# A change to a kernel

A Trainium2 kernel in raw Bass. Each change is traced through the code before it is run; then its result is given, and at the end why.

## The inputs

From the reference program:

~~~python
D_MODEL = 1024
BATCH = 1
SEQ = 1024
DEPTH = 1
CHUNK = 64
NORM_EPS = 1e-6
HG_HEADS = 4
HG_DK = 128
HG_DV = 128
HG_KEY = HG_HEADS * HG_DK
HG_VAL = HG_HEADS * HG_DV
GLA_HEADS = 4
GLA_DK = 64
GLA_DV = 128
GLA_KEY = GLA_HEADS * GLA_DK
GLA_VAL = GLA_HEADS * GLA_DV
GLA_RANK = 16
GLA_TAU = 16.0
ML_HEADS = 4
ML_DK = 64
ML_DV = 128
ML_KEY = ML_HEADS * ML_DK
ML_VAL = ML_HEADS * ML_DV
CONV_K = 4
D_MIX = HG_VAL + GLA_VAL + ML_VAL
SEGMENTS = (
    ("hg_q", HG_KEY), ("hg_f", HG_KEY), ("hg_i", HG_VAL), ("hg_z", HG_VAL),
    ("gla_q", GLA_KEY), ("gla_k", GLA_KEY), ("gla_v", GLA_VAL), ("gla_a", GLA_RANK), ("gla_z", GLA_VAL),
    ("ml_q", ML_KEY), ("ml_k", ML_KEY), ("ml_v", ML_VAL), ("ml_i", ML_HEADS), ("ml_f", ML_HEADS),
    ("ml_o", ML_VAL), ("ml_z", ML_VAL),
)
N_IN = (3 * HG_KEY + HG_VAL) - HG_KEY + HG_VAL + (2 * GLA_KEY + 2 * GLA_VAL + GLA_RANK) + (2 * ML_KEY + 3 * ML_VAL + 2 * ML_HEADS)
_first_inputs = first_inputs
RET_HEADS = 4
def setup_inputs(seed=0):
    out = dict(first_inputs(seed))
    for name, value in second_inputs(seed + 1).items():
        if name != "x":
            out[name + "_2"] = value
    for name, value in third_inputs(seed + 2).items():
        if name != "x":
            out[name + "_3"] = value
    return out
def setup_inputs(seed=0):
    import zlib
    import numpy as np
    out = dict(_drawn_inputs(seed))
    spreads = {}
    factors = {}
    for name, (base, spread) in spreads.items():
        noise = np.random.default_rng([zlib.crc32(name.encode()), seed]).standard_normal(out[name].shape)
        drawn = base * np.exp(spread * noise) if base else spread * noise
        out[name] = jnp.asarray(drawn.astype(out[name].dtype))
    for name, factor in factors.items():
        out[name] = (out[name] * factor).astype(out[name].dtype)
    return out
~~~

## The kernel

This version passes the check below. Parts that the changes do not touch are left out, as marked.

~~~python
from contextlib import ExitStack
import numpy as np
import concourse.bass as bass
from concourse import mybir
from concourse.alu_op_type import AluOpType as ALU
ACT = mybir.ActivationFunctionType
F32 = mybir.dt.float32
F32R = mybir.dt.float32r
U32 = mybir.dt.uint32
P = 128
T = 1024
D = 1024
KD = D // P
C = 128
NCH = T // C
NORM_EPS = 1e-6
# ... lines 17 to 19 left out
    at, out = 0, {}
# ... lines 21 to 25 left out
    def __init__(self, eng, sem, base=0):
        self.eng, self.sem, self.base, self.k = eng, sem, base, 0
# ... lines 28 to 40 left out
def flat(ap):
    return ap.rearrange("p a t -> p (a t)")
def chunks(ap, n=NCH):
    return ap.rearrange("p (c t) -> p c t", c=n)
class Stage:
# ... lines 46 to 55 left out
        Stage.cleared = []
        Stage.ended = Stage.ended + self.sems
    def sb(self, name, shape, dt=F32):
        return self.ctx.enter_context(self.nc.sbuf_tensor(f"{self.name}_{name}", shape, dt, side=self.side))
    def sem(self, name):
        self.sems.append(self.nc.alloc_semaphore(f"{self.name}_{name}"))
        return self.sems[-1]
    def block(self):
        block = self.ctx.enter_context(self.nc.Block())
        @block.gpsimd
        def _(pool):
            for s in Stage.ended:
                pool.sem_clear(s)
            Stage.cleared, Stage.ended = Stage.cleared + Stage.ended, []
        return block
class Core:
    pass
def pair(core, n):
    return core.ps[:, n * T:(n + 1) * T]
class TokenScales:
    def __init__(self, core, st, g1, g2, x, parked, park):
        self.core, self.g1, self.g2, self.x, self.parked, self.park = core, g1, g2, x, parked, park
        self.acc, self.sq = st.sb("acc", [P, 2, T]), st.sb("sq", [P, 2, T])
        self.last, self.var = st.sb("last", [P, 2]), st.sb("var", [P, 2, NCH])
        self.sums = pair(core, 2)[:, 0:2 * NCH].rearrange("p (n c) -> p n c", n=2)
        self.rest = pair(core, 2)[:, 512:512 + 2 * NCH].rearrange("p (c n) -> p c n", n=2)
        self.gains_step, self.squared, self.summed, self.totalled, self.var_step, self.var_ready, self.rooted = (
            st.sem(n) for n in ("gains_step", "squared", "summed", "totalled", "var_step", "var_ready", "rooted"))
# ... lines 84 to 88 left out
    def gains(self, dve):
        core = self.core
# ... lines 91 to 96 left out
    def square(self, act, e, added):
        act.wait_ge(added, e + 1)
        if e >= 3:
            act.wait_ge(self.summed, e - 1)
        dst = self.sq[:, e % 2, :] if e else self.acc[:, 0, :]
        act.activation(dst, self.x[:, e, :], ACT.Square).then_inc(self.squared, 1)
    def sum(self, dve, e):
        g, sq, acc = self.core.gains[:, 0, e:e + 1], self.sq[:, e % 2, :], self.acc
# ... lines 105 to 112 left out
    def add_up(self, pe):
        pe.wait_ge(self.summed, KD - 1)
# ... lines 115 to 118 left out
        ins.then_inc(self.totalled, 1)
        pe.wait_ge(self.squared, KD)
        for c in range(NCH):
            ins = pe.matmul(self.rest[:, c, :], self.sq[:, (KD - 1) % 2, c * C:c * C + C], self.last[:, :],
                            start=True, stop=True)
        ins.then_inc(self.totalled, 1)
    def root(self, act):
        act.wait_ge(self.var_ready, 1)
        act.activation(self.var[:, :, :], self.var[:, :, :], ACT.Sqrt).then_inc(self.rooted, 1)
    def invert(self, dve):
        var, step = self.var, Chain(dve, self.var_step)
        dve.wait_ge(self.totalled, 1)
        step(dve.tensor_copy(var[:, :, :], self.sums))
        dve.wait_ge(self.totalled, 2)
        step(dve.scalar_tensor_tensor(var[:, 0, :], var[:, 0, :], NORM_EPS, self.rest[:, :, 0], ALU.add, ALU.add))
        step(dve.scalar_tensor_tensor(var[:, 1, :], var[:, 0, :], NORM_EPS, var[:, 1, :], ALU.mult, ALU.add))
# ... lines 135 to 141 stand in the diff
        spread_ready, spread_done, normed, rounded, even_cut, odd_cut, side_loaded = (st.sem(n) for n in (
            "spread_ready", "spread_done", "normed", "rounded", "even_cut", "odd_cut", "side_loaded"))
        scale = pair(core, 1)
        cut = (even_cut, odd_cut)
        def cut_h(eng, k):
            eng.wait_ge(rounded, k + 1)
            eng.tensor_tensor(halves[1][:, k, :], h[:, k % ring, :], halves[0][:, k, :], ALU.subtract).then_inc(cut[k % 2], 1)
# ... lines 149 to 155 stand in the diff
            for k in range(KD if park is not None else 0):
# ... lines 157 to 169 stand in the diff
            for half in range(2):
# ... lines 171 to 177 stand in the diff
                act.wait_ge(normed, k + 1)
                act.activation(halves[0][:, k, :], h[:, k % ring, :], ACT.Copy).then_inc(rounded, 1)
        @block.vector
        def _(dve):
            spread_tokens(dve, diag[:, :, :], core.ident[:, :], core.scales[:, 1, :]).then_inc(spread_ready, 1)
            dve.wait_ge(spread_done, 1)
# ... lines 184 to 190 stand in the diff
class Residual:
    def __init__(self, core, st, x, gain):
        self.core, self.x, self.gain, self.diag, self.scale = core, x, gain, st.sb("diag", [P, NCH, C]), pair(core, 2)
        self.spread_ready, self.spread_done = st.sem("spread_ready"), st.sem("spread_done")
    def spread(self, dve):
        spread_tokens(dve, self.diag[:, :, :], self.core.ident[:, :], self.core.scales[:, 0, :]).then_inc(self.spread_ready, 1)
    def multiply(self, pe):
        pe.wait_ge(self.spread_ready, 1)
        for half in range(2):
            ins = pe.matmul(self.scale[:, half * 512:half * 512 + 512], self.core.ones[:, :],
                            flat(self.diag[:, half * NCH // 2:(half + 1) * NCH // 2, :]), start=True, stop=True)
        ins.then_inc(self.spread_done, 1)
    def apply(self, dve, k):
        if k == 0:
            dve.wait_ge(self.spread_done, 1)
        x = self.x[:, k, :]
        dve.scalar_tensor_tensor(x, x, self.core.col(self.gain, k), self.scale, ALU.mult, ALU.mult)
def places(dram, n, first=0):
    return [(dram, first + i, n) for i in range(n)]
def load_input(core, x_dram):
    nc = core.nc
    ring = 4
    with Stage(nc, "ldx") as st:
        xin, squares = st.sb("xin", [P, ring, D]), st.sb("squares", [P, D])
        sums = st.sb("sums", [P, NCH])
        loaded = [st.sem(f"x_loaded{s}") for s in range(ring)]
        turned, kept, cleared, squared, rooted = (st.sem(n) for n in ("turned", "kept", "cleared", "squared", "rooted"))
        block = st.block()
        @block.sync
        def _(sp):
            for c in range(NCH):
                if c >= ring:
                    sp.wait_ge(turned, c + 1 - ring)
                    sp.wait_ge(squared, c + 1 - ring)
                sp.dma_start(xin[:, c % ring, :], x_dram[c * P:(c + 1) * P, :]).then_inc(loaded[c % ring], 16)
        @block.tensor
        def _(pe):
            for c in range(NCH):
                pe.wait_ge(loaded[c % ring], 16 * (c // ring + 1))
                if c >= ring:
                    pe.wait_ge(kept, c + 1 - ring)
                for k in range(KD):
                    ins = pe.transpose(pair(core, c % ring)[:, k * P:(k + 1) * P],
                                       xin[:, c % ring, k * P:(k + 1) * P], core.ident[:, :])
                ins.then_inc(turned, 1)
        @block.scalar
        def _(act):
            act.wait_ge(cleared, 1)
            for c in range(NCH):
                act.wait_ge(loaded[c % ring], 16 * (c // ring + 1))
                if c:
                    act.wait_ge(squared, c)
                act.activation(squares[:, :], xin[:, c % ring, :], ACT.Square, accum_out=sums[:, c:c + 1]).then_inc(squared, 1)
            act.wait_ge(squared, NCH)
            act.activation(sums[:, :], sums[:, :], ACT.Sqrt, scale=1.0 / D, bias=core.const(NORM_EPS)).then_inc(rooted, 1)
        @block.vector
        def _(dve):
            dve.memset(sums[:, :], 0.0).then_inc(cleared, 1)
            dve.tensor_copy(core.gains[:, 1, :], core.cols[:, core.index["norm_w"]:core.index["norm_w"] + KD])
            for c in range(NCH):
                dve.wait_ge(turned, c + 1)
                dve.tensor_copy(core.xT[:, :, c * C:(c + 1) * C], chunks(pair(core, c % ring))).then_inc(kept, 1)
            dve.wait_ge(rooted, 1)
# ... lines 254 to 331 stand in the diff
        self.wt, self.y_hi, self.y_lo = wt, y_hi, y_lo
        self.w = st.sb("w", [P, self.RING, D])
        self.w_hi, self.w_lo = (st.sb(n, [P, self.RING, D], F32R) for n in ("w_hi", "w_lo"))
        self.loaded = [st.sem(f"w_loaded{s}") for s in range(self.RING)]
        self.rounded, self.cut, self.done, self.passed = (st.sem(n) for n in ("w_rounded", "w_cut", "w_done", "w_passed"))
    def load(self, sp, k, u=0, per=0):
        fixed = isinstance(u, int)
        if not fixed or k >= self.RING:
            sp.wait_ge(self.cut, u * per + (k + 1 - self.RING))
        at = (u * per + k) * P if fixed else sp.snap(u * (per * P) + k * P)
        src = self.wt[at:at + P, :] if fixed else self.wt[bass.ds(at, P), :]
        sp.dma_start(self.w[:, k % self.RING, :], src).then_inc(self.loaded[k % self.RING], 16)
    def cut_tile(self, pool, k, u=0, per=0):
        s = k % self.RING
        w, hi, lo = self.w[:, s, :], self.w_hi[:, s, :], self.w_lo[:, s, :]
        if not isinstance(u, int) or k >= self.RING:
            pool.wait_ge(self.done, u * (4 * per) + 4 * (k + 1 - self.RING))
        wait_alone(pool, self.loaded[s], u * (16 * per // self.RING) + 16 * (k // self.RING + 1), self.passed)
        pool.tensor_copy(hi, w).then_inc(self.rounded, 1)
        pool.wait_ge(self.rounded, u * per + (k + 1))
        pool.tensor_tensor(lo, w, hi, ALU.subtract).then_inc(self.cut, 1)
# ... lines 353 to 369 left out
    def passes(self, s, halves, nk=KD, part=0):
        y_hi, y_lo = halves
        for half in range(2):
# ... lines 373 to 379 left out
    def multiply_part(self, pe, out, k, part, halves, y_cut=None):
        nk = KD // 2
        for n, (half, ky, t, w, y, start, stop) in enumerate(self.passes(k % self.RING, halves, nk, part)):
# ... lines 383 to 390 left out
        for n, (part, (half, _, t, w, y, start, stop)) in enumerate(todo):
# ... lines 392 to 400 left out
    def multiply(self, pe, out, k, u=0, per=0, begin=0, end=48, free=None, y_cut=None, halves=None):
        for n, (half, ky, t, w, y, start, stop) in enumerate(self.passes(k % self.RING, halves or (self.y_hi, self.y_lo))):
# ... lines 403 to 417 left out
class Fill:
    def __init__(self, core, st, stream, pair_n, base, before, kinds, places, ring=2):
        self.core, self.stream, self.out, self.slots = core, stream, pair(core, pair_n), 2 * ring
        self.n, self.first, self.per = len(kinds), base + before, before + len(kinds)
        self.kinds, self.places = kinds, places
        self.sb = st.sb("fill_out", [P, 2 * ring, 512])
# ... lines 424 to 434 left out
    def keep(self, act, u, n):
        i, half, s = n // 2, n % 2, n % self.slots
        (func, bias), (park, first, stride) = self.kinds[i], self.places[i]
# ... lines 438 to 442 left out
        at = act.snap(u * (stride * P) + first * P)
        act.wait_ge(self.kept, u * (2 * self.n) + (n + 3))
        act.dma_start(park[bass.ds(at, P), t], self.sb[:, s, :]).then_inc(self.stored[s], 16)
# ... lines 446 to 451 left out
def joined_projection(core, name, stream, base, halves, gates, first, others, dst, back, gain):
    with Stage(core.nc, name) as st:
        sg, first_other, second_other = (st.sb(n, [P, 2, T]) for n in ("sg", "rw", "sb"))
        loaded = [st.sem("loaded0"), st.sem("loaded1")]
        added, gated, g_ready, joined, back_loaded = (st.sem(n) for n in ("added", "gated", "g_ready", "joined", "back_loaded"))
        residual = Residual(core, st, back[0], gain)
        block = st.block()
        @block.sync
        def _(sp):
            for e in range(KD):
                s = e % 2
                if e >= 2:
                    sp.wait_ge(added, e - 1)
# ... lines 465 to 482 stand in the diff
                if e == 1:
                    residual.multiply(pe)
        @block.scalar
        def _(act):
            for e in range(KD):
                act.wait_ge(loaded[e % 2], 48 * (e // 2) + 48)
                act.activation(sg[:, e % 2, :], sg[:, e % 2, :], ACT.Sigmoid).then_inc(g_ready, 1)
# ... lines 490 to 506 left out
def store_output(core, src, out_dram):
    ring = 4
    with Stage(core.nc, "out") as st:
# ... lines 510 to 513 left out
        block = st.block()
        def scale(c):
# ... lines 516 to 521 left out
        def _(pe):
            for c in range(NCH):
                if c >= ring:
                    pe.wait_ge(scaled[c % 2], (c - ring) // 2 + 1)
                for k in range(KD):
                    ins = pe.transpose(pair(core, c % ring)[:, k * P:(k + 1) * P],
                                       src[:, k, c * C:(c + 1) * C], core.ident[:, :])
                ins.then_inc(turned, 1)
        @block.vector
        def _(dve):
            for c in range(0, NCH, 2):
                wait(dve, c)
                dve.tensor_scalar(rows[:, c % ring, :], pair(core, c % ring), scale(c), None, ALU.mult).then_inc(scaled[0], 1)
        @block.scalar
        def _(act):
            for c in range(1, NCH, 2):
                wait(act, c)
                act.activation(rows[:, c % ring, :], pair(core, c % ring), ACT.Copy, scale=scale(c)).then_inc(scaled[1], 1)
        @block.sync
        def _(sp):
            for c in range(NCH):
                sp.wait_ge(scaled[c % 2], c // 2 + 1)
                sp.dma_start(out_dram[c * P:(c + 1) * P, :], rows[:, c % ring, :]).then_inc(stored[c % ring], 16)
            for s in range(ring):
                sp.wait_ge(stored[s], 16 * (NCH // ring))
# ... lines 547 to 568 left out
class Gates:
    H = 4
    def __init__(self, core, st, stream, w_a2, gl, rows_dram, room, scratch):
        self.core, self.stream, self.w_a2, self.gl, self.rows_dram = core, stream, w_a2, gl, rows_dram
        H = self.H
# ... lines 574 to 583 left out
    def load(self, sp):
        sp.dma_start(self.wa2[64:80, :], self.w_a2).then_inc(self.a2_loaded, 16)
    def multiply(self, pe):
        pe.wait_ge(self.a2_loaded, 16)
        pe.wait_ge(self.a_kept, 1)
        pe.wait_ge(self.read, 1)
        for n in range(2):
            for half in range(2):
                t = slice(half * 512, half * 512 + 512)
                ins = pe.matmul(self.out[n][:, t], self.wa2[64:80, n * P:n * P + P], self.aT[:, t], start=True, stop=True)
            ins.then_inc(self.logit_done, 1)
    def activate(self, act):
        core, step = self.core, Chain(act, self.act_step)
# ... lines 597 to 599 left out
        step(act.activation(self.mag, self.mag, ACT.Exp, scale=-1.0))
        act.activation(self.mag, self.mag, ACT.Ln, bias=1.0).then_inc(self.softened, 1)
# ... lines 602 to 609 left out
        act.activation(self.m, self.m, ACT.Exp, scale=-1.0)
# ... lines 611 to 615 left out
    def combine(self, dve, freed):
        core, gl, H = self.core, self.gl, self.H
# ... lines 618 to 625 left out
        for n in range(2):
            dve.wait_ge(self.logit_done, n + 1)
            bias = core.col("gla_b_a2", n)
# ... lines 629 to 650 left out
def hg_branch(core, stream, d, gl, level_mask, fill_kinds, fill_places, parts, y, room):
    units, order = 4, ["f", "q", "v", "z"]
    nt, NE, base = len(order), LEVELS + 1, 1
# ... lines 654 to 657 left out
    with Stage(core.nc, "hg") as st:
# ... lines 659 to 664 left out
        ktok, sq, vT = qs[:, 0, :], qs[:, 1, :], att
# ... lines 666 to 669 left out
        A, B = [pair(core, 0), pair(core, 1)], pair(core, 2)
# ... lines 671 to 673 left out
        block = st.block()
# ... lines 675 to 677 left out
        def _(sp):
            gates.load(sp)
            sp.dma_start(flat(level_mask), d["c_level_mask"]).then_inc(S["mask_loaded"], 16)
            stream.load(sp, 2)
            stream.load_units(sp, base, per, units)
        @block.gpsimd
        def _(pool):
            stream.cut_units(pool, base, per, units)
# ... lines 686 to 747 left out
            act.sem_inc(S["rooted"], 1)
# ... lines 749 to 786 left out
        def _(dve):
# ... lines 788 to 801 left out
            def keep(n, u):
                wait_alone(dve, S["level_done"], u * (LEVELS + 1) + (n + 1), S["passed"])
                src, dst = chunks(A[n % 2]), chunks(att[:, :])
# ... lines 805 to 854 left out
def gla_branch(core, stream, base, source, gl, level_mask, fill_kinds, fill_places, parts, y):
    units, nsub, NE = 2, 2, LEVELS + 1
# ... lines 857 to 859 left out
    with Stage(core.nc, "gla") as st:
# ... lines 861 to 867 left out
        ktok, sq, vT = qs[:, 0, :], qs[:, 1, :], att
# ... lines 869 to 872 left out
        A, B = [pair(core, 0), pair(core, 1)], pair(core, 2)
        def rows(sub):
            return slice(sub * 64, sub * 64 + 64)
        block = st.block()
# ... lines 877 to 894 left out
        def _(pool):
            stream.cut_units(pool, base, fill.n, units)
# ... lines 897 to 1059 left out
def stream_projection(core, name, stream, base, y, back, dst, halves=None, border=None, gained=None):
    with Stage(core.nc, name) as st:
        y_rounded, y_cut, added, back_loaded = (st.sem(n) for n in ("y_rounded", "y_cut", "added", "back_loaded"))
        out = [pair(core, 0), pair(core, 1)]
        halves = halves or (stream.y_hi, stream.y_lo)
        scales = TokenScales(core, st, *border) if border else None
        block = st.block()
        @block.sync
        def _(sp):
            for k in range(KD if back is not None else 0):
                sp.wait_ge(y_cut, k + 1)
                sp.dma_start(dst[:, k, :], back[k * P:(k + 1) * P, :]).then_inc(back_loaded, 16)
            for k in range(2, KD):
                stream.load(sp, base + k)
            for e in range(KD if border else 0):
                scales.store(sp, e, added)
        @block.gpsimd
        def _(pool):
            for k in range(KD - 1):
                stream.cut_tile(pool, base + 1 + k)
        @block.tensor
        def _(pe):
            for e in range(KD):
                if e >= 2:
                    pe.wait_ge(added, e - 1)
                stream.multiply(pe, out[e % 2], base + e, halves=halves, y_cut=y_cut if e == 0 else None)
            if border:
                scales.add_up(pe)
# ... lines 1088 to 1115 left out
def mlstm_branch(core, stream, base, source, rows_dram, x_park, y, x, y_ml):
    units, nsub, H = 2, 2, 4
# ... lines 1118 to 1121 left out
    with Stage(core.nc, "ml") as st:
# ... lines 1123 to 1131 left out
        state, diag = st.sb("state", [P, NCH, P]), st.sb("diag", [P, NCH, C])
        nstate, small = st.sb("nstate", [P, NCH]), st.sb("small", [P, 2, nsub * NCH])
        sq, vT, ktok = brep, att, flat(state[:, :, :])
# ... lines 1135 to 1138 left out
        A, B, F = [pair(core, 0), pair(core, 1)], pair(core, 2), pair(core, 3)
# ... lines 1140 to 1142 left out
        block = st.block()
# ... lines 1144 to 1178 left out
        def _(pool):
            for k in range(KD):
                pool.wait_ge(S["y_rounded"], k + 1)
                pool.tensor_tensor(stream.y_lo[:, k, :], y[:, k, :], stream.y_hi[:, k, :], ALU.subtract).then_inc(S["y_cut"], 1)
            for n in range(KD):
                stream.cut_tile(pool, base + stream.RING - 1 + n)
# ... lines 1185 to 1277 left out
            dve.sem_inc(S["added"], 2)
# ... lines 1279 to 1285 left out
                dve.tensor_tensor(x[:, i, t], F[:, t], x[:, i, t], ALU.add).then_inc(S["added"], 1)
# ... lines 1287 to 1378 left out
        y_rounded, y_cut, added = (st.sem(n) for n in ("y_rounded", "y_cut", "added"))
        out = [pair(core, 0), pair(core, 1)]
        halves = (stream.y_hi, stream.y_lo)
        scales = TokenScales(core, st, *border)
        block = st.block()
        @block.sync
        def _(sp):
            for n in range(2, KD // 2):
                stream.load(sp, base + n)
            for e in range(KD):
                scales.store(sp, e, added)
        @block.gpsimd
        def _(pool):
            for n in range(1, KD // 2):
                stream.cut_tile(pool, base + n)
        @block.tensor
        def _(pe):
            for e in range(KD):
                if e >= 2:
                    pe.wait_ge(added, e - 1)
                stream.multiply_part(pe, out[e % 2], base + e // 2, e % 2, halves, y_cut=y_cut if e == 0 else None)
            scales.add_up(pe)
        @block.scalar
        def _(act):
            for k in range(nk):
                act.activation(halves[0][:, k, :], y[:, k, :], ACT.Copy).then_inc(y_rounded, 1)
            for e in range(KD):
                scales.square(act, e, added)
            scales.root(act)
# ... lines 1408 to 1422 left out
        stream = Stream(st, d["w1"], y_hi, y_lo)
# ... lines 1424 to 1484 left out
def retention_branch(core, stream, d):
    order = ["q0", "q1", "k0", "k1", "v0", "v1", "v2", "v3", "g0", "g1", "g2", "g3"]
    nt, units, NV = len(order), RH, RDV // P
    with Stage(core.nc, "ret") as st:
# ... lines 1489 to 1498 left out
        sq = v[:, :, :, :].rearrange("p c n d -> p (c n d)").rearrange("p (n t) -> p n t", n=NV)
# ... lines 1500 to 1503 left out
        A, B = pair(core, 0), [pair(core, 2), pair(core, 3)]
# ... lines 1505 to 1507 left out
        cut = [8, 24]
        per_chunk_parts = (cut[1] - cut[0]) // NCH
        block = st.block()
        @block.sync
        def _(sp):
            sp.dma_start(rope[:, :, :].rearrange("p a t -> p (a t)"), d["c_rope"]).then_inc(S["tables"], 16)
            sp.dma_start(tab[:, :, :, :].rearrange("p a h t -> p (a h t)"), d["c_ret"]).then_inc(S["tables"], 16)
            stream.load_units(sp, 0, tiles, units)
        @block.gpsimd
        def _(pool):
            stream.cut_units(pool, 1, tiles, units)
# ... lines 1519 to 1675 left out
    ring = len(g_loaded)
    def load(sp, e, added):
        if e >= ring:
            sp.wait_ge(added, e + 1 - ring)
        sp.dma_start(sg[:, e % ring, :], gates[(first + e) * P:(first + e + 1) * P, :]).then_inc(g_loaded[e % ring], 16)
# ... lines 1681 to 1695 left out
        y_rounded, y_cut, gated, added, back_loaded = (st.sem(n) for n in (
            "y_rounded", "y_cut", "gated", "added", "back_loaded"))
        residual = Residual(core, st, back[0], gain)
        load_gate, add = gated_products(core, stream, base, sg, g_loaded, gates, first)
        block = st.block()
# ... lines 1701 to 1714 left out
        def _(pool):
            for e in range(KD):
                stream.cut_tile(pool, base + 1 + e)
        @block.tensor
        def _(pe):
            for e in range(KD):
                if e >= 2:
                    pe.wait_ge(added, e - 1)
                stream.multiply(pe, pair(core, e % 2), base + e, y_cut=y_cut if e == 0 else None)
                if e == 1:
                    residual.multiply(pe)
        @block.scalar
        def _(act):
            for k in range(KD):
                act.activation(stream.y_hi[:, k, :], y[:, k, :], ACT.Copy).then_inc(y_rounded, 1)
# ... lines 1730 to 1741 left out
def convolve(core, dve, pad, acc, u, taken, base, begin=0, end=CW):
# ... lines 1743 to 1757 left out
    nt, ring = 3, 4
# ... lines 1759 to 1764 left out
        (evacuated, gate_stored, padded, multiplied, taken, conv_done, y_rounded, y_cut, gated, added) = (st.sem(n) for n in (
            "evacuated", "gate_stored", "padded", "multiplied", "taken", "conv_done", "y_rounded", "y_cut", "gated", "added"))
        load_gate, add = gated_products(core, stream, base, sg, g_loaded, gates, 0)
# ... lines 1768 to 1770 left out
        block = st.block()
# ... lines 1772 to 1867 left out
        rstd, sq = mean, stage
        load_gate, add = gated_products(core, stream, base, sg, g_loaded, gates, 0)
        block = st.block()
# ... lines 1871 to 1888 left out
        def _(pool):
            for e in range(KD):
                stream.cut_tile(pool, base + 1 + e)
# ... lines 1892 to 1951 left out
        halves = [st.sb(n, [P, KD, T], F32R) for n in ("hi", "lo")]
        stream = Stream(st, d["w2"], *halves)
# ... lines 1954 to 1967 left out
RW_UNIT, SB_UNIT, SSD_TILE, YRS_TILE, YSSD_TILE, O3_TILE = 1, 49, 73, 76, 84, 92
# ... lines 1969 to 1973 left out
    rw, sb = [tile("lo", 0)], []
# ... lines 1975 to 1994 left out
    rw, sb, ssd = (in_tiles(i["w_in_3"][0], t) for t in tile_order_3())
# ... lines 1996 to 2006 left out
def stick_breaking_branch(core, stream, base, y, sb_park, xz_park, gate_park, y_park):
# ... lines 2008 to 2010 left out
    with Stage(core.nc, "sb") as st:
# ... lines 2012 to 2016 left out
        diag = st.sb("diag", [P, 2, C])
# ... lines 2018 to 2030 left out
        def _(sp):
            def load(dst, sem, at):
                src = sb_park[at:at + P, :] if isinstance(at, int) else sb_park[bass.ds(at, P), :]
                sp.dma_start(dst, src).then_inc(sem, 16)
# ... lines 2035 to 2056 left out
        def _(pool):
            stream.cut_units(pool, base, fill.n, units)
# ... lines 2059 to 2169 left out
def ssd_gates(core, stream, base, rows_dram, cols, ct, btok, cb):
    H = SSH
    with Stage(core.nc, "ssdgate") as st:
        pre, bt = st.sb("pre", [P, 2, 3 + T]), st.sb("bt", [P, T])
        raw, mag, dt, cs, ec, de = (st.sb(n, [H, T]) for n in ("raw", "mag", "dt", "cs", "ec", "de"))
# ... lines 2175 to 2181 left out
        def _(sp):
            for n in range(3):
                stream.load(sp, base + stream.RING + n)
            sp.wait_ge(exped, 1)
            sp.dma_start(rows_dram[0:H, :], cs[:, :]).then_inc(stored, 16)
            sp.dma_start(rows_dram[H:2 * H, :], ec[:, :]).then_inc(stored, 16)
            sp.wait_ge(stored, 32)
        @block.gpsimd
        def _(pool):
            for n in range(3):
                stream.cut_tile(pool, base + stream.RING - 1 + n)
# ... lines 2193 to 2265 left out
def ssd_branch(core, stream, base, xz_park, rows_dram, cols, ct, btok, cb, y, y_park, gate_park, out_park):
    units, H = 8, SSH
    colv = cols[:, :].rearrange("p (n c h) -> p n c h", n=3, c=NCH)
    with Stage(core.nc, "ssd") as st:
# ... lines 2270 to 2275 left out
        (pre_set, out_free, conv_done, activated, clamped, expd, att_ready, x_turned, x_ready, update_done, state_ready, out_done,
         z_ready, unit_done, conv_step, dve_step) = (st.sem(n) for n in (
             "pre_set", "out_free", "conv_done", "activated", "clamped", "expd", "att_ready", "x_turned", "x_ready", "update_done",
             "state_ready", "out_done", "z_ready", "unit_done", "conv_step", "dve_step"))
        y_hi, y_lo = (st.sb(n, [P, 4, T], F32R) for n in ("o_hi", "o_lo"))
        raw = (y[:, 4:8, :], st.sb("y_sb", [P, 4, T]))
        sg, ev = st.sb("sg", [P, 2, T]), st.sb("ev", [P, 2, 512])
# ... lines 2283 to 2288 stand in the diff
        heads = [slice(sub * 64, sub * 64 + 64) for sub in range(2)]
# ... lines 2290 to 2295 stand in the diff
            def load_pre(u):
                if u >= 2:
# ... lines 2298 to 2340 left out
            for u in range(units):
# ... lines 2342 to 2349 left out
                if u + 1 < units:
                    stream.load(sp, base + stream.RING + 1 + u)
# ... lines 2352 to 2358 left out
        def _(pool):
            for u in range(units):
                if u % 4 == 0:
                    for k in range(3):
# ... lines 2363 to 2368 stand in the diff
                pe.wait_ge(activated, u + 1)
                for c in range(NCH):
                    s = slice(c * C, c * C + C)
                    ins = pe.transpose(X[:, s], xs[:, u % 2, s], core.ident[:, :])
# ... lines 2373 to 2397 left out
            for u in range(units):
                first = 0 if u == 0 else 16
                fill(u, 0, first)
                update(u)
                fill(u, first, 48)
# ... lines 2403 to 2408 stand in the diff
                act.wait_ge(conv_done, u + 1)
                x = xs[:, u % 2, :]
                act.activation(x, x, ACT.Silu, bias=core.col("ssd_cb", u)).then_inc(activated, 1)
            def clamp(u, sub):
# ... lines 2413 to 2415 left out
                for c in range(NCH):
                    s = slice(c * C, c * C + C)
                    ins = act.activation(att[:, u % 2, sub, s], crep[:, sub, s], ACT.Relu, scale=-1.0,
                                         bias=colv[:, 0, c, u * 2 + sub:u * 2 + sub + 1])
                ins.then_inc(clamped, 1)
            def decays(u):
                act.wait_ge(clamped, 2 * u + 2)
                for sub in range(2):
                    a = att[:, u % 2, sub, :]
                    act.activation(a, a, ACT.Exp, scale=-1.0).then_inc(expd, 1)
            def round_y(b):
                act.wait_ge(y_loaded[b], 64)
                for k in range(4):
                    act.activation(y_hi[:, k, :], raw[b][:, k, :], ACT.Copy).then_inc(y_rounded, 1)
            def keep(u, n):
                half = n % 2
# ... lines 2432 to 2437 stand in the diff
                clamp(0, sub)
            decays(0)
            silu(0)
            round_y(0)
            for u in range(units):
# ... lines 2443 to 2452 left out
                keep(u, 3)
                if u == 3:
# ... lines 2455 to 2460 stand in the diff
            def convolve(u):
                x, taps = xs[:, u % 2, :], Chain(dve, conv_step, 3 * u)
                dve.wait_ge(loaded[u % 2], 16 * (u // 2) + 16)
                if u >= 2:
                    dve.wait_ge(unit_done, u - 1)
                taps(dve.tensor_scalar(x, pre[:, u % 2, 0:T], core.col("ssd_cw0", u), None, ALU.mult))
                for j in range(1, 4):
                    ins = dve.scalar_tensor_tensor(x, pre[:, u % 2, j:j + T], core.col(f"ssd_cw{j}", u), x, ALU.mult, ALU.add)
# ... lines 2469 to 2541 left out
                if u == 3:
                    cut_last(1)
# ... lines 2544 to 2549 stand in the diff
    r, k, v, kk, b, lw, cum, bonus = (F[:, n, :] for n in range(8))
    NL = LEVELS - 1
    with Stage(core.nc, "rw") as st:
        up, yo = st.sb("up", [P, P]), st.sb("yo", [P, T])[:, :]
        raw = st.sb("raw", [P, 1 + T])
# ... lines 2555 to 2557 left out
        X, (XT, al1) = raw[:, 1:], (st.sb(n, [P, T]) for n in ("XT", "al1"))
# ... lines 2559 to 2917 left out
def block_3(core, d):
    nc = core.nc
    with Stage(nc, "b3") as st:
        with Stage(nc, "h3", side="right") as st_h:
            h_hi, h_lo = (st_h.sb(n, [P, KD, T], F32R) for n in ("hT_hi", "hT_lo"))
            stream = Stream(st, d["w3"], h_hi, h_lo)
            with Stage(nc, "consts3") as s1:
# ... lines 2925 to 2927 left out
                with Stage(nc, "rws") as s2:
                    core.level_mask = s2.sb("level_mask", [P, LEVELS, P])
                    norm_and_first_tile(core, "rms3", core.xT, (h_hi, h_lo), stream, pair(core, 2), core.x_parked[1],
                             loads=((mats[:, :, :].rearrange("p a b -> p (a b)"), d["c_mat3"]),
                                    (masks[:, :, :].rearrange("p a b -> p (a b)"), d["c_mask3"]),
                                    (flat(core.level_mask), d["c_level_mask"])))
                    lo = s2.sb("lo", [P, T])
                    rwkv_branch(core, stream, d["w_up"], lo, core.xT, d["y_park"], d["gate_park"], d["sb_park"])
                with Stage(nc, "sbs") as s2:
# ... lines 2937 to 2939 left out
            s2 = st.ctx.enter_context(Stage(nc, "ssds"))
# ... lines 2941 to 2944 left out
        ssd_branch(core, stream, YRS_TILE, d["xz_park"], d["ssd_rows"], cols, ct, btok, cb, y, d["y_park"], d["gate_park"],
                   d["out_park"])
# ... lines 2947 to 2953 stand in the diff
                              border=("final_g_3", "final_g_3", x, None, None), gained=core.xT)
SEG1 = segments([("hg_q", 512), ("hg_f", 512), ("hg_i", 512), ("hg_z", 512), ("gla_q", 256), ("gla_k", 256),
# ... lines 2956 to 2996 left out
def pack_columns(i):
    index, parts, at = {}, [], 0
    for name, vec in columns(i):
        n = -(-vec.size // P)
        col = np.zeros(n * P, np.float32)
# ... lines 3002 to 3034 left out
def build(nc, d, out, index, blocks=(1, 2, 3)):
# ... lines 3036 to 3038 left out
    with ExitStack() as ctx:
# ... lines 3040 to 3045 left out
        core.scales = ctx.enter_context(nc.sbuf_tensor("token_scales", [P, 2, NCH], F32))
        core.gains = ctx.enter_context(nc.sbuf_tensor("border_gains", [P, 2, KD], F32))
# ... lines 3048 to 3056 left out
            def _(sp):
                for n in names:
                    sp.dma_start(tiles[n][:, :], d["c_" + n]).then_inc(got, 16)
                sp.dma_start(core.cols[:, :], d["cols"]).then_inc(got, 16)
                sp.wait_ge(got, 16 * (len(names) + 1))
# ... lines 3062 to 3083 left out
~~~

## The check

Each version is built for the chip and then run in the instruction-level simulator with its race detector on. The run must end, and the outputs must be finite and agree with the reference within bounds. A version can fail by a data race, a semaphore race, a deadlock, NaN or inf, wrong values, a read of memory that it has not written, or a refusal by the build. The simulator fills memory that was never written with NaN and refuses most reads of bytes that still belong to an earlier tile.

## Change 1, to the kernel above

~~~diff
--- before.py
+++ after.py
@@ -135,7 +135,7 @@
         dve.tensor_tensor(var[:, 1, :], var[:, 1, :], self.rest[:, :, 1], ALU.add).then_inc(self.var_ready, 1)
         dve.wait_ge(self.rooted, 1)
         dve.reciprocal(self.core.scales[:, :, :], self.var[:, :, :])
-def norm_and_first_tile(core, name, x, halves, stream, out, parked, loads=(), park=None):
+def norm_and_first_tile(core, name, x, halves, stream, out, parked=None, loads=(), park=None, first=0, gain=None):
     ring = 4
     with Stage(core.nc, name) as st:
         h, diag = st.sb("h", [P, ring, T]), st.sb("diag", [P, NCH, C])
@@ -149,7 +149,7 @@
         block = st.block()
         @block.sync
         def _(sp):
-            for n in range(stream.RING):
+            for n in ((first + stream.RING,) if first else range(stream.RING)):
                 stream.load(sp, n)
             for to, at in loads:
                 sp.dma_start(to, at).then_inc(side_loaded, 16)
@@ -157,13 +157,15 @@
                 sp.dma_start(park[k * P:(k + 1) * P, :], x[:, k, :]).then_inc(parked, 16)
             if loads:
                 sp.wait_ge(side_loaded, 16 * len(loads))
-            sp.wait_ge(parked, 16 * KD)
+            if parked is not None:
+                sp.wait_ge(parked, 16 * KD)
         @block.gpsimd
         def _(pool):
-            stream.cut_tile(pool, 0)
+            if first == 0:
+                stream.cut_tile(pool, 0)
             for k in range(1, KD, 2):
                 cut_h(pool, k)
-            stream.cut_tile(pool, 1)
+            stream.cut_tile(pool, first + 1)
         @block.tensor
         def _(pe):
             pe.wait_ge(spread_ready, 1)
@@ -171,7 +173,7 @@
                 ins = pe.matmul(scale[:, half * 512:half * 512 + 512], core.ones[:, :],
                                 flat(diag[:, half * NCH // 2:(half + 1) * NCH // 2, :]), start=True, stop=True)
             ins.then_inc(spread_done, 1)
-            stream.multiply(pe, out, 0, y_cut=cut)
+            stream.multiply(pe, out, first, y_cut=cut, halves=halves)
         @block.scalar
         def _(act):
             for k in range(KD):
@@ -184,7 +186,7 @@
             for k in range(KD):
                 if k >= ring:
                     dve.wait_ge(cut[k % 2], (k - ring) // 2 + 1)
-                dve.scalar_tensor_tensor(h[:, k % ring, :], x[:, k, :], core.gains[:, 1, k:k + 1], scale, ALU.mult, ALU.mult) \
+                dve.scalar_tensor_tensor(h[:, k % ring, :], x[:, k, :], core.col(gain, k) if gain else core.gains[:, 1, k:k + 1], scale, ALU.mult, ALU.mult) \
                     .then_inc(normed, 1)
                 if k % 2:
                     cut_h(dve, k - 1)
@@ -254,78 +256,6 @@
             dve.reciprocal(core.scales[:, 1, :], sums[:, :])
 def spread_tokens(dve, diag, ident, values):
     return dve.tensor_tensor(diag, per_chunk(ident), values.unsqueeze(2).to_broadcast([P, NCH, C]), ALU.mult)
-def rms_norm(core, name, src, gain, dst, eps=NORM_EPS, park=None, halves=None, stream=None, loads=()):
-    with Stage(core.nc, name) as st:
-        sq, acc = st.sb("sq", [P, 2, T]), st.sb("acc", [P, T])
-        std, diag = st.sb("std", [P, NCH]), st.sb("diag", [P, NCH, C])
-        (squared, added, summed, rooted, inverted, spread_ready, spread_done, normed, parked, rounded, cut, side_loaded) = (
-            st.sem(n) for n in ("squared", "added", "summed", "rooted", "inverted", "spread_ready",
-                                "spread_done", "normed", "parked", "rounded", "cut", "side_loaded"))
-        total, rstd = pair(core, 0)[:, 0:NCH], pair(core, 1)
-        block = st.block()
-        @block.sync
-        def _(sp):
-            if stream is not None:
-                for n in range(stream.RING):
-                    stream.load(sp, n)
-            for to, at in loads:
-                sp.dma_start(to, at).then_inc(side_loaded, 16)
-            if park is not None:
-                for k in range(KD):
-                    sp.dma_start(park[k * P:(k + 1) * P, :], src[:, k, :]).then_inc(parked, 16)
-                sp.wait_ge(parked, 16 * KD)
-            if loads:
-                sp.wait_ge(side_loaded, 16 * len(loads))
-        if stream is not None:
-            @block.gpsimd
-            def _(pool):
-                stream.cut_tile(pool, 0)
-        @block.scalar
-        def _(act):
-            act.activation(acc[:, :], src[:, 0, :], ACT.Square).then_inc(squared, 1)
-            for k in range(1, KD):
-                if k >= 3:
-                    act.wait_ge(added, k - 2)
-                act.activation(sq[:, k % 2, :], src[:, k, :], ACT.Square).then_inc(squared, 1)
-            act.wait_ge(summed, 1)
-            act.activation(std[:, :], total, ACT.Sqrt, bias=core.const(eps)).then_inc(rooted, 1)
-            if halves:
-                for k in range(KD):
-                    act.wait_ge(normed, k + 1)
-                    act.activation(halves[0][:, k, :], sq[:, k % 2, :], ACT.Copy).then_inc(rounded, 1)
-        @block.tensor
-        def _(pe):
-            pe.wait_ge(added, KD - 1)
-            for c in range(NCH):
-                ins = pe.matmul(total[:, c:c + 1], acc[:, c * C:c * C + C], core.mean_d[:, 0:1], start=True, stop=True)
-            ins.then_inc(summed, 1)
-            pe.wait_ge(spread_ready, 1)
-            for half in range(2):
-                ins = pe.matmul(rstd[:, half * 512:half * 512 + 512], core.ones[:, :],
-                                flat(diag[:, half * NCH // 2:(half + 1) * NCH // 2, :]), start=True, stop=True)
-            ins.then_inc(spread_done, 1)
-        @block.vector
-        def _(dve):
-            for k in range(1, KD):
-                dve.wait_ge(squared, k + 1)
-                if k >= 2:
-                    dve.wait_ge(added, k - 1)
-                dve.tensor_tensor(acc[:, :], acc[:, :], sq[:, k % 2, :], ALU.add).then_inc(added, 1)
-            dve.wait_ge(rooted, 1)
-            dve.reciprocal(std[:, :], std[:, :]).then_inc(inverted, 1)
-            dve.wait_ge(inverted, 1)
-            spread_tokens(dve, diag[:, :, :], core.ident[:, :], std[:, :]).then_inc(spread_ready, 1)
-            dve.wait_ge(spread_done, 1)
-            for k in range(KD + 1):
-                if k < KD:
-                    if halves and k >= 2:
-                        dve.wait_ge(cut, k - 1)
-                    dve.scalar_tensor_tensor(sq[:, k % 2, :] if halves else dst[:, k, :], src[:, k, :], core.col(gain, k),
-                                             rstd, ALU.mult, ALU.mult).then_inc(normed, 1)
-                if halves and k:
-                    dve.wait_ge(rounded, k)
-                    dve.tensor_tensor(halves[1][:, k - 1, :], sq[:, (k - 1) % 2, :], halves[0][:, k - 1, :],
-                                      ALU.subtract).then_inc(cut, 1)
 class Stream:
     RING = 2
     def __init__(self, st, wt, y_hi, y_lo):
@@ -465,18 +395,19 @@
                 for to, at in ((sg, gates[(first + e) * P:(first + e + 1) * P, :]), (first_other, others[e * P:(e + 1) * P, :]),
                                (second_other, others[(KD + e) * P:(KD + e + 1) * P, :])):
                     sp.dma_start(to[:, s, :], at).then_inc(loaded[s], 16)
-                stream.load(sp, base + stream.RING + e)
+                if e:
+                    stream.load(sp, base + stream.RING + e)
                 if e < KD // 2:
                     for k in range(2 * e, 2 * e + 2):
                         sp.dma_start(back[0][:, k, :], back[1][k * P:(k + 1) * P, :]).then_inc(back_loaded, 16)
             sp.wait_ge(back_loaded, 16 * KD)
         @block.gpsimd
         def _(pool):
-            for n in range(KD):
+            for n in range(1, KD):
                 stream.cut_tile(pool, base + stream.RING - 1 + n)
         @block.tensor
         def _(pe):
-            for e in range(KD):
+            for e in range(1, KD):
                 if e >= 2:
                     pe.wait_ge(added, e - 1)
                 stream.multiply(pe, pair(core, e % 2), base + e, halves=halves)
@@ -2283,6 +2214,10 @@
         y_loaded = [st.sem("rw_loaded"), st.sem("sb_loaded")]
         y_rounded, y_cut, kept, gated = (st.sem(n) for n in ("y_rounded", "y_cut", "kept", "gated"))
         g_loaded, stored = ([st.sem(f"{n}{e}") for e in range(2)] for n in ("g_loaded", "stored"))
+        acc, sq = raw[1][:, 0, :], raw[1][:, 1:3, :]
+        var = st.sb("var", [P, NCH])
+        squared, summed, totalled, var_step, var_ready, rooted = (
+            st.sem(n) for n in ("squared", "summed", "totalled", "var_step", "var_ready", "rooted"))
         c_loaded, e_loaded = st.sem("c_loaded"), st.sem("e_loaded")
         loaded, z_loaded = ([st.sem(f"{n}{par}") for par in range(2)] for n in ("loaded", "z_loaded"))
         A, F, X, U = (pair(core, n) for n in range(4))
@@ -2290,6 +2225,9 @@
         def g_rows(u):
             g = u // 4
             return slice(g * 64, g * 64 + 64)
+        def squares(u):
+            return {5: (0, 1, 2), 6: (3, 4), 7: (5, 6)}.get(u, ())
+        total, rest = X[:, 0:NCH], X[:, 512:512 + NCH]
         block = st.block()
         @block.sync
         def _(sp):
@@ -2363,6 +2301,12 @@
                         pool.wait_ge(y_rounded, u + k + 1)
                         pool.tensor_tensor(y_lo[:, k, :], raw[u // 4][:, k, :], y_hi[:, k, :], ALU.subtract).then_inc(y_cut, 1)
                 stream.cut_tile(pool, base + stream.RING - 1 + u)
+                for e in squares(u):
+                    if e:
+                        pool.wait_ge(squared, e + 1)
+                        if e >= 2:
+                            pool.wait_ge(summed, e - 1)
+                        pool.tensor_tensor(acc, acc, sq[:, e % 2, :], ALU.add).then_inc(summed, 1)
         @block.tensor
         def _(pe):
             def turn(u):
@@ -2403,6 +2347,15 @@
                 products(u)
                 if u + 1 < units:
                     turn(u + 1)
+            pe.wait_ge(summed, units - 2)
+            for c in range(NCH):
+                ins = pe.matmul(total[:, c:c + 1], acc[:, c * C:c * C + C], core.mean_d[:, 0:1], start=True, stop=True)
+            ins.then_inc(totalled, 1)
+            pe.wait_ge(squared, units)
+            for c in range(NCH):
+                ins = pe.matmul(rest[:, c:c + 1], sq[:, (units - 1) % 2, c * C:c * C + C], core.mean_d[:, 0:1],
+                                start=True, stop=True)
+            ins.then_inc(totalled, 1)
         @block.scalar
         def _(act):
             def silu(u):
@@ -2432,6 +2385,12 @@
                 act.wait_ge(gated, 4 * u + n + 1)
                 act.wait_ge(stream.done, 4 * (base + u) + n + 1)
                 act.activation(ev[:, half, :], F[:, half * 512:half * 512 + 512], ACT.Copy).then_inc(kept, 1)
+            def square(e):
+                act.wait_ge(y_cut, 8)
+                act.wait_ge(unit_done, e + 1)
+                if e >= 3:
+                    act.wait_ge(summed, e - 2)
+                act.activation(sq[:, e % 2, :] if e else acc, y[:, e, :], ACT.Square).then_inc(squared, 1)
             act.sem_inc(kept, 2)
             act.sem_inc(gated, 2)
             for sub in range(2):
@@ -2455,6 +2414,11 @@
                     round_y(1)
                 if u + 1 < units:
                     silu(u + 1)
+                for e in squares(u):
+                    square(e)
+            square(units - 1)
+            act.wait_ge(var_ready, 1)
+            act.activation(var[:, :], var[:, :], ACT.Sqrt).then_inc(rooted, 1)
         @block.vector
         def _(dve):
             step = Chain(dve, dve_step)
@@ -2544,6 +2508,13 @@
             dve.wait_ge(out_done, units)
             take_out(units - 1)
             finish(units - 1)
+            dve.wait_ge(totalled, 1)
+            dve.tensor_copy(var[:, :], total).then_inc(var_step, 1)
+            dve.wait_ge(totalled, 2)
+            dve.wait_ge(var_step, 1)
+            dve.scalar_tensor_tensor(var[:, :], var[:, :], NORM_EPS, rest, ALU.add, ALU.add).then_inc(var_ready, 1)
+            dve.wait_ge(rooted, 1)
+            dve.reciprocal(core.scales[:, 1, :], var[:, :])
 def rwkv_branch(core, stream, w_up, lo, F, y_park, gate_park, sb_park):
     order = ["r", "k", "v", "g"]
     nt, units = 4, 4
@@ -2947,7 +2918,7 @@
         with Stage(nc, "y3", side="right") as st_y:
             halves = [st_y.sb(n, [P, KD, T], F32R) for n in ("y_hi", "y_lo")]
             x = st_y.sb("x", [P, KD, T])
-            rms_norm(core, "rms_ssd", y, "ssd_ng", None, halves=halves)
+            norm_and_first_tile(core, "rms_ssd", y, halves, stream, pair(core, 0), first=YSSD_TILE, gain="ssd_ng")
             joined_projection(core, "yssd", stream, YSSD_TILE, halves, d["gate_park"], 2 * KD, d["out_park"], core.xT,
                               (x, d["x_park"]), "final_gain_2")
             stream_projection(core, "o3", stream, O3_TILE, core.xT, None, x, halves,
~~~

### Trace

1. Hunks in order.
- `norm_and_first_tile` gains `parked=None`, `first`, `gain`. Its load list, the parked wait, both `cut_tile` calls, the `multiply` arguments and the gain operand change.
- `rms_norm` is deleted.
- `joined_projection` starts its stream loads, cuts and multiplies at index 1.
- `ssd_branch` gains `acc` and `sq` over `raw[1]` rows 0 to 2, `var`, six semaphores, and `total` and `rest` in X (pair 2). Pool gets adds, PE two column groups, ACT squares and a root, DVE the tail to `core.scales[:, 1, :]`.
- `block_3` calls `norm_and_first_tile(... y, halves, stream, pair(core, 0), first=YSSD_TILE, gain="ssd_ng")`.

2. Tile numbers: YRS_TILE = 76, YSSD_TILE = 84, RING = 2. In `ssd_branch`, `stream.load(sp, base + stream.RING + 1 + u)` runs for u = 0..6, giving tiles 79..85. Pool cuts `base + 1 + u`, giving 77..84. So on entry to the norm, tiles through 84 are cut (`cut` = 85) and tile 85 is loaded or in flight in slot 1.
- Norm SP loads tile 86: it waits `cut` >= 85, which is met. Slot 0 held tile 84, already cut.
- Norm Pool cuts tile 85: it waits `done` >= 4*84 = 336, the end of tile 83, the last SSD fill. `loaded[1]` must reach 16*43 = 688, the 43rd odd tile, which is tile 85. This closes without PE progress.
- PE multiplies tile 84.

3. `joined_projection`: loads are 87..93 for e = 1..7, cuts are 86..92 for n = 1..7, multiplies are 85..91. Load 87 waits `cut` >= 86, met by tile 85's cut in the norm. Cut 86 waits `done` >= 340, the end of tile 84. The last cut, 92, leaves O3_TILE = 92 ready and 93 loaded, as `stream_projection` needs. No tile is loaded, cut or multiplied twice.

4. Does e = 0 still find its product? The norm writes pair 0, and pair 0 is what e % 2 = 0 selects. The norm's scale is pair 1, and joined e = 1 writes it only in the next block. At e = 2 PE waits `added` >= 1 before overwriting pair 0. `residual.multiply(pe)` is keyed to e == 1, still inside the range, and uses pair 2. The DVE body of this stage is left out; tile 84's `done` count is global to the stream and is reached either way.

5. Norm waits with the new arguments: `park` is None so that loop is empty, `loads` is empty so no `side_loaded` wait, and `parked` None skips its wait. `cut_h` on Pool takes odd k and on DVE even k, each with its own semaphore. At k = 4 DVE waits `cut[0]` >= 1, from its own k = 0. At k = 7 it waits `cut[1]` >= 2, Pool's k = 3. Pool's tile-85 cut stands after its `cut_h` calls and its waits are already met. `halves=halves` matters: products must use y3's halves, and the first caller passes `(h_hi, h_lo)`, the same tensors its Stream holds. `core.col(gain, k)` is the operand form that `rms_norm` and `Residual` use.

6. SBUF: the norm stage holds h at 16 KiB plus diag at 4 KiB. `joined_projection` in the same enclosing stages holds three 8 KiB rings plus a 4 KiB diag, 28 KiB. The norm therefore fits. In the SSD stage, var adds little; `acc` and `sq` are views.

7. Are the bytes of `raw[1]` free? They receive the second y half by DMA; ACT rounds them at u = 3 after `y_loaded[1]` reaches 64, and Pool cuts k = 0..2 at u = 4 with waits 5, 6, 7. `act.wait_ge(y_cut, 8)` asks for both groups of four: three Pool cuts each, plus one `cut_last` each. The body of `cut_last` is left out; if it increments `y_cut` once, 8 means all readers are finished. The first square comes at u = 5, after both groups should be issued.

8. Sum by hand. e = 0 writes acc, squared = 1. e = 1 writes sq[1]. e = 2 writes sq[0], never used before. Pool e = 1 waits squared >= 2, then summed = 1. Pool e = 2 waits squared >= 3 and summed >= 1. ACT e = 3 reuses sq[1] after summed >= 1, the add of e = 1. e = 6 reuses sq[0] after summed >= 4, the add of e = 4. The final e = 7 reuses sq[1] after summed >= 5. Pool adds e = 1..6, so summed ends at 6 = units - 2. PE reads acc at that value and sq[7 % 2] after squared >= 8. Each semaphore has one incrementer. The Pool wait between adds also orders acc's read after write.

9. Is there a cycle? At u = 5, ACT needs unit_done 3; at u = 6, 5; at u = 7, 7. DVE ends with `take_out(units - 1)`, `finish(units - 1)` outside its loop, suggesting finish lags one unit, so finish(6) falls in iteration 7. ACT's squares come after that iteration's printed keeps and next `silu`, so DVE should not need anything behind them. Pool at u = 5 has cut tile 82 before its adds; ACT's u = 5 work needs only tile 81. At u = 6 tile 83 is cut first, and ACT needs tile 82. At u = 7 ACT needs tile 83, already cut. No circular wait appears in the printed lines.

10. Does ACT read final y? `square` waits unit_done e + 1. The increment's place is left out; `convolve` uses that same count to free xs, consistent with a unit's end. y[:, 4:8] was also raw[0], but its later squares wait for units 5 to 8.

11. PSUM: total is X columns 0..7 in bank 4, rest is columns 512..519 in bank 5. The DVE copy of total may overlap PE writing rest, but the banks differ, which the Trainium skill's PSUM page permits. Earlier X readers copy out turned x for unit 7; PE's update of unit 7 would consume those copies, though that wait is unseen. Each column is a single start/stop matmul, so clearing written bits harms no accumulation.

12. The tail: copy, wait var_step 1, then `scalar_tensor_tensor` with SBUF in0 and one PSUM tensor, legal for VectorE. var = total + eps + rest matches mean plus epsilon if `mean_d` is 1/D, as in the removed code. ACT roots after var_ready; DVE inverts after rooted. `core.scales[:, 1, :]` is read by the next stage after the block ends. Residual uses index 0, untouched.

13. Removed `rms_norm`: its only printed call is replaced, and its waits on its own cut and rounded leave with it. Left-out lines might hold another call, but nothing printed shows one.

14. Weighing: tile accounting, the ring of squares and bank use all agree. The riskiest new access is ACT writing `acc` and `sq` over `raw[1]`, closed by `act.wait_ge(y_cut, 8)`; next is PE's reuse of X, which rests partly on unseen waits. The forecast is a pass.

Verdict before the run: it passes the check (chance of passing: 80 in 100).

### Result

The version passed the check. It also gave the right result on a Trainium2 chip.

## Why change 1 passed

A near version read memory that it had not written, or went out of bounds:

~~~text
RuntimeError: Attempt to read data for sbuf tensor h3_hT_hi (id: 101) accessed memory that's potentially conflicting with
  - y3_y_hi (line 59, 
~~~

From that version to this one:

~~~diff
--- before.py
+++ after.py
@@ -174,5 +174,5 @@
                                 flat(diag[:, half * NCH // 2:(half + 1) * NCH // 2, :]), start=True, stop=True)
             ins.then_inc(spread_done, 1)
-            stream.multiply(pe, out, first, y_cut=cut)
+            stream.multiply(pe, out, first, y_cut=cut, halves=halves)
         @block.scalar
         def _(act):
~~~

The place that could most easily have broken is which pair of tensors the moved YSSD_TILE product reads. `stream` is built in `block_3` with `Stream(st, d["w3"], h_hi, h_lo)`, and those halves belong to stage `h3`, on the right side. That stage has ended by the time `with Stage(nc, "y3", side="right") as st_y` allocates its own `y_hi` and `y_lo`.

`Stream.multiply` takes `halves or (self.y_hi, self.y_lo)`. Without an argument it would therefore read `h3_hT_hi`, whose bytes `y3_y_hi` now holds. The norm writes `halves[0]` and `halves[1]`, which are y3's tensors. The changed call, `stream.multiply(pe, out, first, y_cut=cut, halves=halves)`, makes the product read what the norm wrote.

The near version lacks only `halves=halves`, and its message names exactly that pair: `h3_hT_hi` conflicting with `y3_y_hi`. The deciding rule comes from the code's default together with the check's refusal to read bytes that belong to another tile.

The earlier norm in `block_3` is unaffected, because it passes `(h_hi, h_lo)` while `h3` is open. The old `joined_projection` did the tile-84 product with `halves=halves`, which protected it there.

The tile counts also close: the SSD stage cuts through 84 and loads through 85, the norm loads 86, cuts 85 and multiplies 84, and the joined stage multiplies 85 to 91.

The trace in hindsight. The forecast was right. Step 5 decided it, by noting that the products must use y3's halves; it did not add that stage `h3` has ended, which is what the near version's message shows. The recount gives 688 for `loaded[1]`, `done` waits of 336 and 340, a last `summed` of 6, and 20 KiB for the norm against 28 KiB for the joined stage. Steps 4, 7, 9, 10 and 11 rested on left-out lines: the joined DVE body, `cut_last`, the `unit_done` increment and the last readers of X. The passing check, with its race detector, and the correct chip run show no failure at any of them.

To carry over. When a product moves into a helper that calls a method with default operands, check that the tensors behind those defaults are still allocated at the new call and are the ones the helper has just written.
